# A change to a kernel

A Trainium2 kernel in Tile for eight cores. Each change is traced through the code before it is run; then its result is given, and at the end why.

## The inputs

From the reference program:

~~~python
D_MODEL = 2048
BATCH = 1
SEQ = 256
DEPTH = 1
D_FF = 5632
A_HEADS = 8
A_HEAD_DIM = 128
Q_LORA = 512
KV_LORA = 256
IDX_HEADS = 16
IDX_DIM = 128
TOPK_MAX = 256
Q_BLOCK = 128
B_HEADS = 8
B_HEAD_DIM = 128
CONV_WIDTH = 4
CHUNK = 64
B_WIDTH = B_HEADS * B_HEAD_DIM
D_MIX = A_HEADS * A_HEAD_DIM + B_WIDTH
IN_SPLITS = (Q_LORA, KV_LORA, IDX_DIM, IDX_HEADS, B_WIDTH, B_WIDTH, B_WIDTH, B_WIDTH, B_HEADS, B_HEADS)
D_IN = sum(IN_SPLITS)
DEEPNORM_ALPHA = (2.0 * DEPTH) ** 0.25
DEEPNORM_BETA = (8.0 * DEPTH) ** -0.25
EPS = 1e-6
kernel_name = 'hybrid_dsa_gdn_macaron_block'
~~~

The reference program's inputs, by name, type and shape, before any split over the cores:

~~~text
x: bfloat16 [1, 256, 2048]
ffn1_w_gate: bfloat16 [1, 2048, 5632]
ffn1_w_up: bfloat16 [1, 2048, 5632]
ffn1_w_down: bfloat16 [1, 5632, 2048]
ln1_g: bfloat16 [1, 2048]
ln1_b: bfloat16 [1, 2048]
w_in: bfloat16 [1, 2048, 5024]
q_norm_g: bfloat16 [1, 512]
kv_norm_g: bfloat16 [1, 256]
w_uq: bfloat16 [1, 512, 8, 128]
w_uk: bfloat16 [1, 8, 128, 256]
w_uv: bfloat16 [1, 8, 256, 128]
w_q_idx: bfloat16 [1, 512, 2048]
k_idx_ln_g: bfloat16 [1, 128]
k_idx_ln_b: bfloat16 [1, 128]
conv_w: bfloat16 [1, 4, 3072]
a_log: bfloat16 [1, 8]
dt_bias: bfloat16 [1, 8]
o_norm_g: bfloat16 [1, 128]
w_out: bfloat16 [1, 2048, 2048]
ln2_g: bfloat16 [1, 2048]
ln2_b: bfloat16 [1, 2048]
ffn2_w_gate: bfloat16 [1, 2048, 5632]
ffn2_w_up: bfloat16 [1, 2048, 5632]
ffn2_w_down: bfloat16 [1, 5632, 2048]
ln3_g: bfloat16 [1, 2048]
ln3_b: bfloat16 [1, 2048]
~~~

## The kernel

This version passes the check below. Parts that the changes do not touch are left out, as marked.

~~~python
from concourse import mybir
import concourse.bass as bass
A8 = ("core_a", "core_b", "hbm")
BF = mybir.dt.bfloat16
F32 = mybir.dt.float32
I32 = mybir.dt.int32
ALU = mybir.AluOpType
ACTF = mybir.ActivationFunctionType
AX = mybir.AxisListType
GROUPS = [list(range(8))]
ALPHA = 2.0 ** 0.25
EPS = 1e-6
# ... lines 13 to 26 left out
def kernel(tc, ins, outs):
    nc = tc.nc
    V, S, P, T, Q = nc.vector, nc.scalar, nc.gpsimd, nc.tensor, nc.sync
# ... lines 30 to 36 left out
    ):
        def psA(shape, dt=F32, name="psa"):
            return pp.tile(shape, dt, name=name, tag="A", bufs=3)
        def psG(shape, dt=F32, name="psg"):
            return pp.tile(shape, dt, name=name, tag="G", bufs=3)
        def psB(shape, dt=F32, name="psb"):
            return pp.tile(shape, dt, name=name, tag="B", bufs=2)
        class Arena:
# ... lines 45 to 47 left out
            def tile(self, shape, dt, name, at=None, tag=None):
                n = 1
                for v in shape[1:]:
                    n *= v
                n = (n * (2 if dt == BF else 4) + 31) // 32 * 32
                if at is None:
                    o = self.at
                    self.at += n
                else:
                    o = at if isinstance(at, int) else self.off[at]
                self.off[name] = o
                return ar.tile(shape, dt, name=name, tag=name, offset=o)
        ap = Arena()
        hhs = [ap.tile([128, 6, 2, 256], BF, "hh1"), None]
        zzs = [ap.tile([128, 4, 2, 128], F32, "zz1"), None, None]
        hT = ap.tile([128, 8, 16, 32], BF, "hT")
        h1 = ap.tile([128, 16, 32], F32, "h1")
        h2 = ap.tile([128, 16, 32], F32, "h2")
        kva = ap.tile([128, 8, 3, 32], F32, name="kva")
# ... lines 67 to 69 left out
        STAGE = ap.at
        class Comm:
            def __init__(self, *outs):
                self.cm = tc.collective(replica_groups=GROUPS, shared_outs=list(outs), sems=len(outs))
                self.cc = self.cm.__enter__()
                self.sems = list(self.cc.sems)
            def _go(self, dst, src, **kw):
                r = self.sems.pop(0)
                inc = self.cc.remote_dma_broadcast_einops(dst, src, remote_sem=r, **kw)
                self.cc.wait_inc(r, inc, acquire=[dst])
                if not self.sems:
                    self.cm.__exit__(None, None, None)
            def a2a(self, dst, src):
                self._go(dst, src, rearrange="R p S f -> S p R f")
            def allgather(self, dst, src):
                self._go(dst, src, repeat="R p f -> S p R f")
# ... lines 86 to 92 stand in the diff
            if depth and len(inflight) >= depth:
                tc.add_manual_dep(d.ins, inflight[-depth].ins.name, SYNC, reason="load depth")
            inflight.append(d)
            return d
        pid_q = Q.partition_id()
        pid_v = V.partition_id()
        xtok = ap.tile([128, 2, 2048], BF, name="xtok")
        xv = ins["x"][0].rearrange("(i p) d -> p i d", p=128)
        for c in range(4):
            eng = S if c % 2 else Q
            eng.dma_start(out=xtok[:, :, c * 512:(c + 1) * 512], in_=xv[:, :, c * 512:(c + 1) * 512])
        def ffn_weights(pref, dup, depth):
            wx = r1.tile([128, 16, 768], BF, name=pref + "wx", tag=pref + "wx", offset=0)
# ... lines 106 to 127 stand in the diff
        startup.__enter__()
        dxi = ap.tile([128, 128], I32, name="dxi")
        P.iota(dxi[:], pattern=[[1, 128]], base=0, channel_multiplier=-1)
        dx = ap.tile([128, 128], F32, name="dx")
        V.tensor_copy(dx[:], dxi[:])
        idf = cp.tile([128, 128], F32, name="idf")
        V.tensor_scalar(idf[:], dx[:], 0.0, None, ALU.is_equal)
        idb = cp.tile([128, 128], BF, name="idb")
        V.tensor_copy(idb[:], idf[:])
# ... lines 137 to 139 left out
        for kp in range(8):
            pt = psB([128, 2, 256], BF, name="xtp")
            for kk in range(2):
                k = kp * 2 + kk
                for i in range(2):
                    T.transpose(pt[:, kk, i * 128:(i + 1) * 128], xtok[:, i, k * 128:(k + 1) * 128], idb[:])
            (S.copy if kp % 2 else V.tensor_copy)(xT[:, kp * 2:kp * 2 + 2, :], pt[:])
        vec = ap.tile([128, 128], BF, name="vec")
        P.memset(vec[:], 0.0)
        row = 0
        vrow = {}
        for nm in ("ln1_g", "ln1_b", "ln2_g", "ln2_b", "ln3_g", "ln3_b", "q_norm_g", "kv_norm_g", "k_idx_ln_g", "k_idx_ln_b", "o_norm_g"):
            n = ins[nm].shape[1] // 128
            S.dma_start(out=vec[row:row + n, :], in_=ins[nm][0].rearrange("(k p) -> k p", p=128))
# ... lines 154 to 157 left out
        for s in range(3):
            S.dma_start(out=vec[row:row + 4, :], in_=ins["conv_w"][0][:, bass.ds(pid_s * 128 + 1024 * s, 128)])
            row += 4
        alog = cp.tile([128, 1], BF, name="alog")
        S.dma_start(out=alog[:], in_=ins["a_log"][:, :].to_broadcast([128, 1]))
        dtb = cp.tile([128, 1], BF, name="dtb")
        S.dma_start(out=dtb[:], in_=ins["dt_bias"][:, :].to_broadcast([128, 1]))
# ... lines 165 to 184 left out
        ones_b = cp.tile([128, 128], BF, name="ones_b")
        P.memset(ones_b[:], 1.0)
        ones_o = cp.tile([128, 128], BF, name="ones_o")
        P.memset(ones_o[:], 1.0 / 128)
        epsc = cp.tile([128, 1], F32, name="epsc")
# ... lines 190 to 192 left out
        onec = ones_f[:, 0:1]
        same = cp.tile([128, 128], F32, name="same")
# ... lines 195 to 214 left out
        rep = cp.tile([128, 128], F32, name="rep")
# ... lines 216 to 231 left out
        cm = cp.tile([128, 256], F32, name="cm")
        V.tensor_scalar(cm[:], dist[:], 0.0, NEG, ALU.is_lt, ALU.mult)
        biasA = cp.tile([128, 2, 256], F32, name="biasA")
# ... lines 235 to 239 left out
        diag = cp.tile([128, 12, 128], BF, name="diag")
# ... lines 241 to 251 left out
        def vcol(nm):
            r, n = vrow[nm]
            return vT[:, r:r + n]
# ... lines 255 to 258 left out
        def ffn(w, rhs, hl, emit, ks=tuple(range(16))):
            wx, wy, wd = w
            hh = hhs[0] if hl else ap.tile([128, 6, 2, 256], BF, "hh2", at="hh1")
            def group_mm(js, ps_new):
                pss = [ps_new([128, 2, 256], name="gu") for _ in js]
# ... lines 264 to 275 left out
            def hidden(j, ps):
                n = 128 if j < 5 else 64
                sg = rot.tile([128, 256], F32, name="sg", bufs=2)
# ... lines 279 to 288 left out
            for grp, new in (((0, 1, 2), psA), ((3, 4, 5), psG)):
                pss = group_mm(grp, new)
# ... lines 291 to 295 left out
            for c in range(4):
                for b in range(2):
                    ps = psB([128, 2, 256], name="dn")
                    for kk in range(2):
                        dt = c * 4 + b * 2 + kk
                        ds = slice(dt * 128, (dt + 1) * 128)
# ... lines 302 to 314 left out
        def ln_chunk(zz, i, pst):
            c, q0, q1 = CHUNKS[i]
            qs = slice(q0 * 32, q1 * 32)
            S.activation(zz[:, c, 1, qs], zz[:, c, 0, qs], ACTF.Square)
            T.matmul(pst[:, :, qs], ones_ln[:], zz[:, c, :, qs], start=(i == 0), stop=(i == 4), skip_group_check=True)
        def ln_chunk_b(zz, i, pst):
            c, q0, q1 = CHUNKS[i]
            qs = slice(q0 * 32, q1 * 32)
            zb = rot.tile([128, 2, 128], BF, name="zb", bufs=2)
            S.activation(zb[:, 1, qs], zz[:, c, 0, qs], ACTF.Square)
# ... lines 325 to 327 left out
        def ln_finish(zz, pst, g, b, epst, dests, wide=False):
            st = rot.tile([128, 2, 32], F32, name="st")
            if wide:
                V.tensor_reduce(st[:], pst[:].rearrange("p a (q t) -> p a t q", q=4), AX.X, ALU.add)
# ... lines 332 to 334 left out
            var = rot.tile([128, 32], F32, name="var")
            V.tensor_tensor(var[:], mu, mu, ALU.mult)
            V.tensor_tensor(var[:], st[:, 1, :], var[:], ALU.subtract)
            rs = rot.tile([128, 32], F32, name="rs")
            S.activation(rs[:], var[:], ACTF.Ln, bias=epst[:])
            S.activation(rs[:], rs[:], ACTF.Exp, scale=-0.5)
            u = rot.tile([128, 4, 4, 32], F32, name="zg", bufs=1)
            zc = zz[:, :, 0, :].rearrange("p c (q t) -> p c q t", q=4)
            def vec_(v, q0, q1, c0, c1):
# ... lines 344 to 349 stand in the diff
                    uu = u[:, c0:c1, q0:q1, :]
                    eng.tensor_tensor(uu, zc[:, c0:c1, q0:q1, :], tok(mu, *a), ALU.subtract)
                    eng.tensor_tensor(uu, uu, vec_(g, *a), ALU.mult)
# ... lines 353 to 358 stand in the diff
        zz1 = zzs[0]
        def chunk_bufs(dt, srcs, dsts, pre):
            ss, dd = [], []
            for i, (c, q0, q1) in enumerate(CHUNKS):
                ss.append(ap.tile([128, 8, q1 - q0, 32], dt, f"{pre}s{i}", at=srcs[i]))
                dd.append(ap.tile([128, 8, (q1 - q0) * 32], dt, f"{pre}d{i}", at=dsts[i]))
            return ss, dd
        def emitter(cm, ss, dd, zz, res, pst, stats):
            def emit(c, b, ps):
# ... lines 368 to 371 left out
                S.copy(src[:, :, o:o + 2, :].rearrange("p s k t -> p k s t"), ps[:].rearrange("p k (s t) -> p k s t", s=8))
                if b * 2 + 2 < q1:
                    return
                cm.a2a(dst[:], src[:].rearrange("p s k t -> p s (k t)"))
                red = rot.tile([128, 128], F32, name="red")
                n = (q1 - q0) * 32
                V.tensor_reduce(red[:, 0:n], dst[:].rearrange("p r f -> p f r"), AX.X, ALU.add)
                V.scalar_tensor_tensor(zz[:, c, 0, q0 * 32:q1 * 32], res[:, c * 4 + q0:c * 4 + q1, :].rearrange("p k t -> p (k t)"), 2.0 * ALPHA,
                                       red[:, 0:n], ALU.mult, ALU.add)
                stats(zz, i, pst)
            return emit
        t0, t1, t2 = ap.off["xtok"], ap.off["trl"], ap.off["xT"]
        rss, rsd = chunk_bufs(F32, (t2, t2 + 4096, t2, t2 + 4096, t2 + 6144), (t1, t1 + 4096, t0, t0 + 4096, t0 + 6144), "rs")
        cm1 = Comm(*[t[:] for t in rsd], hT[:].rearrange("p r k t -> p r (k t)"))
        pst1 = psA([128, 2, 128], name="pst1")
        emit1 = emitter(cm1, rss, rsd, zz1, xo, pst1, ln_chunk)
        ffn(f1, lambda k: xT[:, k, :], True, emit1)
        win = ins["w_in"][0]
        wab = wp.tile([128, 16, 16], BF, name="wab")
        load(in_=win[:, 5008:5024].rearrange("(k p) f -> p k f", p=128), out=wab[:])
        wuk = wp.tile([128, 8, 256], BF, name="wuk")
        load(out=wuk[:], in_=ins["w_uk"][0].rearrange("h d r -> d h r"))
        wlat = r1.tile([128, 16, 912], BF, name="wlat", offset=0)
        for kc in range(8):
            load(out=wlat[:, kc * 2:(kc + 1) * 2, :],
                 in_=win[kc * 256:(kc + 1) * 256, 0:912].rearrange("(k p) f -> p k f", p=128))
        wgdn = r1.tile([128, 4, 16, 128], BF, name="wgdn", offset=29184)
        def load_gdn(i, **kw):
# ... lines 400 to 407 stand in the diff
                       [(0, 4, h1hl[:, 0].rearrange("p (c q) t -> p c q t", q=4),
                         lambda: cm1.allgather(hT[:].rearrange("p r k t -> p r (k t)"), h1hl[:, 0].rearrange("p k t -> p (k t)")))], wide=True)
        ln_full(h1[:], u1, vcol("ln1_b"))
        cm2 = Comm(kva[:].rearrange("p r j t -> p r (j t)"), oaa[:], oba[:], md[:])
        gate = V.tensor_tensor(h1hl[:, 1], h1[:], h1hl[:, 0], ALU.subtract)
        wqi = r1.tile([128, 4, 2048], BF, name="wqi", offset=45568)
        for k in range(4):
            load(out=wqi[:, k, :], in_=ins["w_q_idx"][0][k * 128:(k + 1) * 128, :], after=gate)
# ... lines 416 to 427 stand in the diff
            for k in range(16):
                T.matmul(pl[0:m, j, :], wlat[:, k, j * 128:j * 128 + m], h1hl[:, :, k, :], start=(k == 0), stop=(k == 15))
        lhi = rot.tile([128, 8, 32], F32, name="lhi", tag="tmp2k", bufs=2)
        lat = ap.tile([128, 8, 32], F32, name="lat")
        S.copy(lhi[:, 0:7, :], pl[:, 0:7, 32:64])
        V.tensor_tensor(lat[:, 0:7, :], pl[:, 0:7, 0:32], lhi[:, 0:7, :], ALU.add)
        S.copy(lhi[0:16, 7, :], pl[0:16, 7, 32:64])
# ... lines 435 to 440 stand in the diff
        for k in range(2):
            T.matmul(pls[:, 1, :], o256[:], sq[:, 4 + k, :], start=False, stop=False, skip_group_check=True)
        T.matmul(pls[:, 2, :], o128[:], sq[:, 6, :], start=False, stop=False, skip_group_check=True)
        T.matmul(pls[:, 3, :], o128[:], lat[:, 6, :], start=False, stop=True, skip_group_check=True)
        kvx = ap.tile([128, 3, 32], F32, name="kvx")
# ... lines 446 to 449 left out
        V.tensor_tensor(lst[:, 2, :], lst[:, 2, :], sm[:, 0, :], ALU.subtract)
        S.activation(lst[:, 0:3, :], lst[:, 0:3, :], ACTF.Ln, bias=epsc[:])
        S.activation(lst[:, 0:3, :], lst[:, 0:3, :], ACTF.Exp, scale=-0.5)
        V.tensor_tensor(sm[:, 1, :], lat[:, 6, :], lst[:, 3, :], ALU.subtract)
        V.scalar_tensor_tensor(sm[:, 1, :], sm[:, 1, :], vcol("k_idx_ln_g"), lst[:, 2, :], ALU.mult, ALU.mult)
        V.tensor_scalar(kvx[:, 2, :], sm[:, 1, :], vcol("k_idx_ln_b"), None, ALU.add)
        for j in range(2):
            V.scalar_tensor_tensor(kvx[:, j, :], lat[:, 4 + j, :], vcol("kv_norm_g")[:, j:j + 1], lst[:, 1, :], ALU.mult, ALU.mult)
        cm2.allgather(kva[:].rearrange("p r j t -> p r (j t)"), kvx[:].rearrange("p j t -> p (j t)"))
        cq = ap.tile([128, 4, 32], F32, name="cq")
        V.tensor_tensor(cq[:], lat[:, 0:4, :], vcol("q_norm_g").unsqueeze(2).to_broadcast([128, 4, 32]), ALU.mult)
        V.tensor_tensor(cq[:], cq[:], lst[:, 0, :].unsqueeze(1).to_broadcast([128, 4, 32]), ALU.mult)
        cqhl = ap.tile([128, 4, 2, 32], BF, name="cqhl")
        V.tensor_copy(cqhl[:, :, 0, :], cq[:])
        V.tensor_tensor(cqhl[:, :, 1, :], cq[:], cqhl[:, :, 0, :], ALU.subtract)
        pw = psA([32, 16], name="pw")
# ... lines 466 to 488 stand in the diff
        gx = ap.tile([128, 2], F32, name="gx")
        V.tensor_scalar(gx[:], pgt[:, :, 0], dtf[:], None, ALU.add)
        ga = ap.tile([128, 2, 2], F32, name="ga")
        V.tensor_scalar(ga[:, 1, :], pgt[:, :, 1], -80.0, None, ALU.max)
        S.activation(ga[:, 0, :], gx[:], ACTF.Abs)
        S.activation(ga[:], ga[:], ACTF.Exp, scale=-1.0)
        S.activation(ga[:], ga[:], ACTF.Ln, bias=onec)
        gg = ap.tile([128, 2], F32, name="gg")
        V.scalar_tensor_tensor(gg[:], gx[:], 0.0, ga[:, 0, :], ALU.max, ALU.add)
        V.tensor_scalar(gg[:], gg[:], nexpa[:], None, ALU.mult)
        bt = ap.tile([128, 2], F32, name="bt")
        S.activation(bt[:], ga[:, 1, :], ACTF.Exp, scale=-1.0)
# ... lines 501 to 506 stand in the diff
        gc = ap.tile([128, 2, 2], F32, name="gc")
        V.tensor_copy(gc[:], pgc[:])
        ksc = ap.tile([128, 2, 2], F32, name="ksc")
        gcb = ap.tile([128, 2, 2], F32, name="gcb")
        V.tensor_tensor(gcb[:, 0, :], gc[:, 0, :], ga[:, 1, :], ALU.subtract)
        V.tensor_tensor(gcb[:, 1, :], gc[:, 1, :], gc[:, 0, :], ALU.subtract)
        S.activation(ksc[:], gcb[:], ACTF.Exp)
        pgr = psG([128, 2, 128], name="pgr")
        pgr2 = psG([128, 2, 128], name="pgr2")
        for i in range(2):
            T.matmul(pgr[:, i, :], gB[:, 0, i, :], tri[:], start=True, stop=True)
        for i in range(2):
            T.matmul(pgr2[:, i, :], gB[:, 0, i, :], tri[:], start=True, stop=False)
            T.matmul(pgr2[:, i, :], gB[:, 1, i, :], nidf[:], start=False, stop=True)
        eg = ap.tile([128, 2, 128], F32, name="eg")
        S.activation(eg[:], pgr[:], ACTF.Exp)
        uT = ap.tile([128, 3, 2, 128], F32, name="uT")
        for i in range(2):
            V.scalar_tensor_tensor(uT[:, 1, i, :], pgr2[:, i, :], gc[:, 0, i:i + 1], mT[:], ALU.subtract, ALU.add)
            V.scalar_tensor_tensor(uT[:, 2, i, :], pgr[:, i, :], gcb[:, 0, i:i + 1], mL[:], ALU.subtract, ALU.add)
            V.scalar_tensor_tensor(uT[:, 0, i, :], pgr[:, i, :], gc[:, 0, i:i + 1], mT[:], ALU.subtract, ALU.add)
        DT = ap.tile([128, 2, 2, 128], F32, name="DT")
        S.activation(DT[:], uT[:, 0:2], ACTF.Exp)
# ... lines 530 to 570 stand in the diff
            T.matmul(pKK[:, i, :], kn[:, cs], kn[:, cs], start=True, stop=True)
        AT = ap.tile([128, 2, 128], BF, name="AT")
        V.tensor_tensor(AT[:], pKK[:], DT[:, 1], ALU.mult)
        xt0 = DL
        V.tensor_tensor(xt0[:], pKK[:], DL[:], ALU.mult)
        ATl = ap.tile([128, 6, 2, 128], BF, name="ATl", at="uT")
        for b in range(6):
            (V if b == 0 else P).tensor_tensor(ATl[:, b], AT[:], lev[:, b, :].unsqueeze(1).to_broadcast([128, 2, 128]), ALU.mult)
        XX = ap.tile([128, 2, 2, 128], BF, name="XX")
# ... lines 580 to 586 stand in the diff
            Y = rot.tile([128, 2, 128], BF, name="Y")
# ... lines 588 to 593 stand in the diff
            for i in range(2):
                T.matmul(pZ[:, 1, i, :], Y[:, i, :], XX[:, 1, i, :], start=False, stop=(i == 1), skip_group_check=True)
            Xn = rot.tile([128, 2, 2, 128], BF, name="Xn")
            if b < 5:
                V.tensor_copy(Xn[:, 0], pZ[:, 0])
                S.copy(Xn[:, 1], pZ[:, 1])
# ... lines 600 to 619 stand in the diff
            T.transpose(ptk[:, 1, i, :], vv[:, i * 128:(i + 1) * 128], idb[:])
        kbe = ap.tile([128, 2, 128], BF, name="kbe")
        kd = ap.tile([128, 2, 128], BF, name="kd")
        vb = ap.tile([128, 2, 128], BF, name="vb")
        for i in range(2):
# ... lines 625 to 695 stand in the diff
                T.matmul(pq[:, h, :], wuq[:, k, h * 128:(h + 1) * 128], cqhl[:, k, :, :], start=(k == 0), stop=(k == 3))
        qf = ap.tile([128, 8, 32], F32, name="qf")
        tq2 = rot.tile([128, 8, 32], F32, name="tq2", tag="tmp2k", bufs=2)
        S.copy(tq2[:], pq[:, :, 32:64])
        V.tensor_tensor(qf[:], pq[:, :, 0:32], tq2[:], ALU.add)
# ... lines 701 to 706 stand in the diff
            pq = psA([128, 8, 64], name="pq")
            for h in range(8):
# ... lines 709 to 733 stand in the diff
            V.match_replace(sc[:], m8[:], sc[:], MARK)
        V.tensor_scalar(sc[:], sc[:], -2.0e38, NEG, ALU.is_gt, ALU.mult)
        V.tensor_tensor(att[:], att[:], sc[:].unsqueeze(1).to_broadcast([128, 2, 256]), ALU.add)
        nmx = ap.tile([128, 2], F32, name="nmx")
        V.tensor_reduce(nmx[:], att[:], AX.X, ALU.max, negate=True)
        pe = ap.tile([128, 2, 256], F32, name="pe", at="qi")
        ssum = ap.tile([128, 2], F32, name="ssum")
        for g in range(2):
            S.activation(pe[:, g, :], att[:, g, :], ACTF.Exp, bias=nmx[:, g:g + 1], accum_out=ssum[:, g:g + 1])
        V.reciprocal(ssum[:], ssum[:])
# ... lines 744 to 758 stand in the diff
                T.transpose(pT[:, st_, g * 128:(g + 1) * 128], pb[:, g, st_ * 128:(st_ + 1) * 128], idb[:])
        pTs = ap.tile([128, 2, 256], BF, name="pTs", at="qhl")
        V.tensor_copy(pTs[:], pT[:])
        po = psA([128, 2, 256], name="po")
        for j in range(2):
            for st_ in range(2):
                T.matmul(po[:, j, :], kvt[:, st_, j * 128:(j + 1) * 128], pTs[:, st_, :], start=(st_ == 0), stop=(st_ == 1))
        ol = ap.tile([128, 2, 256], BF, name="ol", at="qf")
        V.tensor_copy(ol[:], po[:])
        pov = psA([128, 8, 32], name="pov")
        for h in range(8):
            for j in range(2):
# ... lines 771 to 776 stand in the diff
        at_s = [STAGE + 8192 + o for o in (0, 2048, 4096, 6144, 7168)]
        rst, rsu = chunk_bufs(BF, at_s, [o + 8192 for o in at_s], "rt")
        oall = ap.tile([128, 2, 8, 256], BF, name="oall", at=STAGE + 24576)
        pm = [psB([128, 256], name=f"pm{j}") for j in range(2)]
# ... lines 781 to 787 left out
        ms = ap.tile([128, 8, 2, 32], F32, name="ms", at=STAGE + 2048)
        for j in range(2):
            (S.copy, V.tensor_copy)[j](ms[:, :, j, :], pm[j][:].rearrange("p (s t) -> p s t", s=8))
        cm2.a2a(md[:], ms[:].rearrange("p s j t -> p s (j t)"))
        cm3 = Comm(*[hT2[:, h].rearrange("p r k t -> p r (k t)") for h in range(2)], *[t[:] for t in rsu], oall[:, 0], oall[:, 1])
        zz2 = ap.tile([128, 4, 2, 128], F32, name="zz2", at="zz1")
        pst2 = psA([128, 2, 32], name="pst")
        V.scalar_tensor_tensor(zz2[:, :, 0, :], h1[:].rearrange("p (c k) t -> p c (k t)", c=4), ALPHA,
                               md[:].rearrange("p (c a) f -> p c (a f)", c=4), ALU.mult, ALU.add)
        for c in range(5):
            ln_chunk_b(zz2, c, pst2)
        h2b = ap.tile([128, 2, 8, 32], BF, name="h2b", at=STAGE)
        def send2(h):
            return lambda: cm3.allgather(hT2[:, h].rearrange("p r k t -> p r (k t)"), h2b[:, h].rearrange("p k t -> p (k t)"))
        u2 = ln_finish(zz2, pst2, vcol("ln2_g"), vcol("ln2_b"), epsc,
                       [(h * 2, h * 2 + 2, h2b[:, h].rearrange("p (c q) t -> p c q t", q=2), send2(h)) for h in range(2)])
        ln_full(h2[:], u2, vcol("ln2_b"))
        tc.keep_in_program_order(S.preload_act_table_set("silu_and_others"))
        zz3 = ap.tile([128, 4, 2, 128], F32, name="zz3", at="zz1")
        pst3 = psA([128, 2, 32], name="pst3")
# ... lines 808 to 826 left out
~~~

## The check

Each version is built for the chip and then run in the instruction-level simulator with its race detector on. The run must end, and the outputs must be finite and agree with the reference within bounds. A version can fail by a data race, a semaphore race, a deadlock, NaN or inf, wrong values, a read of memory that it has not written, or a refusal by the build. The simulator fills memory that was never written with NaN and refuses most reads of bytes that still belong to an earlier tile. Tile gives a tile its slot at its first write; tiles of one tag take their slots in the order in which the code first writes them, while other ready work may be reordered; a deadlock over slots is found when the kernel is built.

## Change 1, to the kernel above

~~~diff
--- before.py
+++ after.py
@@ -86,7 +86,7 @@
         SYNC = mybir.DependencyInfo(mybir.DependencyClass.Sync, mybir.DependencyReason.DATA)
         NOSYNC = mybir.DependencyInfo(mybir.DependencyClass.NoSync, mybir.DependencyReason.DATA)
         inflight = []
-        def load(depth=3, after=None, **kw):
+        def load(depth=2, after=None, **kw):
             d = Q.dma_start(**kw)
             if after is not None:
                 tc.add_manual_dep(d.ins, after.ins.name, SYNC, reason="load gate")
@@ -106,22 +106,43 @@
             wy = r1.tile([128, 16, 640], BF, name=pref + "wy", tag=pref + "wy", offset=24576)
             wd = r1.tile([128, 6, 2048], BF, name=pref + "wd", tag=pref + "wd", offset=45568)
             sg, su = [ins[pref + n][0].rearrange("(k p) f -> p k f", p=128) for n in ("_w_gate", "_w_up")]
-            for kc in range(4):
+            def ld_x(kc, part):
                 ks = slice(kc * 4, (kc + 1) * 4)
-                load(depth, out=wx[:, ks, 0:448], in_=sg[:, ks, 0:448])
-                load(depth, out=wy[:, ks, 256:640], in_=su[:, ks, 0:384])
-            for kc in range(4):
+                if part:
+                    load(depth, out=wx[:, ks, 448:768], in_=su[:, ks, 384:704])
+                else:
+                    load(depth, out=wx[:, ks, 0:448], in_=sg[:, ks, 0:448])
+            def ld_y(kc, part):
                 ks = slice(kc * 4, (kc + 1) * 4)
-                load(depth, out=wx[:, ks, 448:768], in_=su[:, ks, 384:704])
-                load(depth, out=wy[:, ks, 0:256], in_=sg[:, ks, 448:704])
+                if part:
+                    load(depth, out=wy[:, ks, 0:256], in_=sg[:, ks, 448:704])
+                else:
+                    load(depth, out=wy[:, ks, 256:640], in_=su[:, ks, 0:384])
             dsrc = ins[pref + "_w_down"][0]
-            for c in range(4):
+            def ld_d(c):
                 cs = slice(c * 512, (c + 1) * 512)
                 load(depth, out=wd[:, 0:3, cs], in_=dsrc[0:384, cs].rearrange("(k p) f -> p k f", p=128))
                 load(depth, out=wd[:, 3:5, cs], in_=dsrc[448:704, cs].rearrange("(k p) f -> p k f", p=128))
                 load(depth, out=wd[0:64, 5, cs], in_=dsrc[384:448, cs])
                 if dup:
                     load(depth, out=wd[64:128, 5, cs], in_=dsrc[384:448, cs])
+            q4 = range(4)
+            if dup:
+                for part in range(2):
+                    for kc in q4:
+                        ld_x(kc, part)
+                        ld_y(kc, part)
+                for c in q4:
+                    ld_d(c)
+            else:
+                for part in range(2):
+                    for kc in q4:
+                        ld_x(kc, part)
+                for c in q4:
+                    ld_d(c)
+                for part in range(2):
+                    for kc in q4:
+                        ld_y(kc, part)
             return wx, wy, wd
         f1 = ffn_weights("ffn1", True, 0)
         startup = tc.manual_schedule(engines={mybir.EngineType.DVE, mybir.EngineType.Activation, mybir.EngineType.Pool, mybir.EngineType.PE})
@@ -344,6 +365,8 @@
                 return v.rearrange("p (c q) -> p c q", q=4)[:, c0:c1, q0:q1].unsqueeze(3).to_broadcast([128, c1 - c0, q1 - q0, 32])
             def tok(v, q0, q1, c0, c1):
                 return v.unsqueeze(1).unsqueeze(1).to_broadcast([128, c1 - c0, q1 - q0, 32])
+            order = tc.manual_schedule(engines={mybir.EngineType.DVE, mybir.EngineType.Pool})
+            order.__enter__()
             for q0, q1, out, then in dests:
                 for eng, c0, c1 in ((P, 0, 1), (V, 1, 4)):
                     a = (q0, q1, c0, c1)
@@ -353,6 +376,7 @@
                     eng.tensor_tensor(uu, uu, tok(rs[:], *a), ALU.mult)
                     eng.tensor_tensor(out[:, c0:c1], uu, vec_(b, *a), ALU.add)
                 then()
+            order.__exit__(None, None, None)
             return u
         def ln_full(h, u, b):
             V.tensor_tensor(h, u[:].rearrange("p c q t -> p (c q) t"), b.unsqueeze(2).to_broadcast([128, 16, 32]), ALU.add)
@@ -400,8 +424,8 @@
             for kc in range(2):
                 load(out=wgdn[:, i, kc * 8:(kc + 1) * 8],
                      in_=win[kc * 1024:(kc + 1) * 1024, bass.ds(pid_q * 128 + (912 + 1024 * i), 128)].rearrange("(k p) f -> p k f", p=128), **kw)
-        for i in (1, 0, 2, 3):
-            load_gdn(i)
+        load_gdn(1)
+        load_gdn(2)
         ap.at = STAGE
         h1hl = ap.tile([128, 2, 16, 32], BF, name="h1hl")
         u1 = ln_finish(zz1, pst1, vcol("ln1_g"), vcol("ln1_b"), epsc4,
@@ -416,12 +440,16 @@
         wuq = r1.tile([128, 4, 1024], BF, name="wuq", offset=45568 + 16384)
         for k in range(2):
             load(out=wuq[:, k * 2:k * 2 + 2, :], in_=ins["w_uq"][0][k * 256:(k + 1) * 256].rearrange("(k p) h d -> p k (h d)", p=128), after=gate)
+        load_gdn(0)
+        load_gdn(3)
         wuv = wp.tile([128, 8, 2, 128], BF, name="wuv")
         for kc in range(2):
             load(out=wuv[:, kc * 4:(kc + 1) * 4], in_=ins["w_uv"][0][kc * 4:(kc + 1) * 4].rearrange("h (j p) d -> p h j d", p=128))
         wout = wp.tile([128, 16, 256], BF, name="wout")
         for kc in range(2):
             load(out=wout[:, kc * 8:(kc + 1) * 8], in_=ins["w_out"][0][kc * 1024:(kc + 1) * 1024].rearrange("(k p) f -> p k f", p=128))
+        pe_order = tc.manual_schedule(engines={mybir.EngineType.PE})
+        pe_order.__enter__()
         pl = psA([128, 8, 64], name="pl")
         for j in range(8):
             m = 128 if j < 7 else 16
@@ -435,6 +463,50 @@
         V.tensor_tensor(lat[0:16, 7, :], pl[0:16, 7, 0:32], lhi[0:16, 7, :], ALU.add)
         sq = ap.tile([128, 7, 32], F32, name="sq")
         S.activation(sq[:], lat[:, 0:7, :], ACTF.Square)
+        wsel = ap.tile([128, 16, 2], BF, name="wsel")
+        for i in range(2):
+            w = V.tensor_copy(wsel[:, :, i:i + 1], wab[:, :, bass.ds(pid_v + 8 * i, 1)])
+            tc.add_manual_dep(w.ins, gate.ins.name, NOSYNC, reason="after ln1")
+        pab = psG([2, 256], name="pab")
+        for k in range(16):
+            T.matmul(pab[:], wsel[:, k, :], hT[:, :, k, :], start=(k == 0), stop=(k == 15))
+        abs_ = ap.tile([2, 256], F32, name="abs_")
+        S.copy(abs_[:], pab[:])
+        def sigm(e, x):
+            S.activation(e, x, ACTF.Exp, scale=-1.0)
+            S.activation(e, e, ACTF.Ln, bias=onec)
+            S.activation(e, e, ACTF.Exp, scale=-1.0)
+        xpad = ap.tile([128, 3, 260], BF, name="xpad")
+        P.memset(xpad[:, :, 0:3], 0.0)
+        ee = ap.tile([128, 4, 256], F32, name="ee", at="hh1")
+        qk = ap.tile([128, 2, 256], F32, name="qk", at=ap.off["hh1"] + 4096)
+        sqk = ap.tile([128, 2, 256], BF, name="sqk")
+        rn = ap.tile([128, 2, 256], F32, name="rn", at="zz1")
+        qkn = ap.tile([128, 2, 256], BF, name="qkn")
+        vv = ap.tile([128, 256], BF, name="vv")
+        qn, kn = qkn[:, 0, :], qkn[:, 1, :]
+        def project(i):
+            pg = psG([128, 256], name="pg")
+            for k in range(16):
+                T.matmul(pg[:], wgdn[:, i, k, :], hT[:, :, k, :], start=(k == 0), stop=(k == 15))
+            return pg
+        def conv_in(s, pg):
+            S.copy(xpad[:, s, 3:259], pg[:])
+        def conv(s):
+            pc = psB([128, 256], name="pc")
+            for w in range(4):
+                T.matmul(pc[:], diag[:, s * 4 + w, :], xpad[:, s, w:w + 256], start=(w == 0), stop=(w == 3))
+            sigm(ee[:, s, :], pc[:])
+            o = qk[:, s, :] if s < 2 else vv[:]
+            V.tensor_tensor(o, ee[:, s, :], pc[:], ALU.mult)
+        def l2n(s):
+            S.activation(sqk[:, s, :], qk[:, s, :], ACTF.Square)
+            pq_ = psG([128, 256], name="pss")
+            T.matmul(pq_[:], ones_b[:], sqk[:, s, :], start=True, stop=True)
+            S.activation(rn[:, s, :], pq_[:], ACTF.Ln, bias=epsc[:])
+            S.activation(rn[:, s, :], rn[:, s, :], ACTF.Exp, scale=-0.5)
+            V.scalar_tensor_tensor(qkn[:, s, :], qk[:, s, :], 128.0 ** -0.5 if s == 0 else 1.0, rn[:, s, :], ALU.mult, ALU.mult)
+        conv_in(1, project(1))
         pls = psA([128, 4, 32], name="pls")
         for k in range(4):
             T.matmul(pls[:, 0, :], o512[:], sq[:, k, :], start=(k == 0), stop=False, skip_group_check=True)
@@ -466,23 +538,6 @@
         T.transpose(pw[:], lat[0:16, 7, :], idf[0:16, 0:16])
         wtk = ap.tile([32, 16], F32, name="wtk")
         V.tensor_copy(wtk[:], pw[:])
-        pw2 = psA([128, 16], name="pw2")
-        T.matmul(pw2[:], rep[0:32, :], wtk[:], start=True, stop=True)
-        wcol = ap.tile([128, 4], F32, name="wcol")
-        for hh_ in range(4):
-            V.tensor_copy(wcol[hh_ * 32:hh_ * 32 + 32, :], pw2[hh_ * 32:hh_ * 32 + 32, :].rearrange("p (g h) -> p g h", h=4)[:, :, hh_])
-        selw = ap.tile([128, 4, 128], F32, name="selw")
-        for g in range(4):
-            P.tensor_scalar(selw[:, g, :], rep[:], wcol[:, g:g + 1], None, ALU.mult)
-        wsel = ap.tile([128, 16, 2], BF, name="wsel")
-        for i in range(2):
-            w = V.tensor_copy(wsel[:, :, i:i + 1], wab[:, :, bass.ds(pid_v + 8 * i, 1)])
-            tc.add_manual_dep(w.ins, gate.ins.name, NOSYNC, reason="after ln1")
-        pab = psG([2, 256], name="pab")
-        for k in range(16):
-            T.matmul(pab[:], wsel[:, k, :], hT[:, :, k, :], start=(k == 0), stop=(k == 15))
-        abs_ = ap.tile([2, 256], F32, name="abs_")
-        S.copy(abs_[:], pab[:])
         pgt = psG([128, 2, 2], name="pgt")
         for i in range(2):
             T.matmul(pgt[:, i, :], abs_[:, i * 128:(i + 1) * 128], idf[0:2, 0:2], start=True, stop=True)
@@ -501,6 +556,15 @@
         gB = ap.tile([128, 2, 2, 128], F32, name="gB")
         V.tensor_copy(gB[:, 0], gg[:].unsqueeze(2).to_broadcast([128, 2, 128]))
         V.tensor_copy(gB[:, 1], ga[:, 1, :].unsqueeze(2).to_broadcast([128, 2, 128]))
+        conv(1)
+        pw2 = psA([128, 16], name="pw2")
+        T.matmul(pw2[:], rep[0:32, :], wtk[:], start=True, stop=True)
+        wcol = ap.tile([128, 4], F32, name="wcol")
+        for hh_ in range(4):
+            V.tensor_copy(wcol[hh_ * 32:hh_ * 32 + 32, :], pw2[hh_ * 32:hh_ * 32 + 32, :].rearrange("p (g h) -> p g h", h=4)[:, :, hh_])
+        selw = ap.tile([128, 4, 128], F32, name="selw")
+        for g in range(4):
+            P.tensor_scalar(selw[:, g, :], rep[:], wcol[:, g:g + 1], None, ALU.mult)
         pgc = psG([128, 2, 2], name="pgc")
         T.matmul(pgc[:, 0, :], tri[:], gg[:], start=True, stop=True)
         T.matmul(pgc[:, 1, :], same[:], gg[:], start=True, stop=True)
@@ -530,41 +594,21 @@
         DL = ap.tile([128, 2, 128], F32, name="DL")
         S.activation(DL[:], uT[:, 2], ACTF.Exp, scale=-1.0)
         P.tensor_tensor(DL[:], DL[:], m1[:].unsqueeze(1).to_broadcast([128, 2, 128]), ALU.mult)
-        def sigm(e, x):
-            S.activation(e, x, ACTF.Exp, scale=-1.0)
-            S.activation(e, e, ACTF.Ln, bias=onec)
-            S.activation(e, e, ACTF.Exp, scale=-1.0)
-        xpad = ap.tile([128, 3, 260], BF, name="xpad")
-        P.memset(xpad[:, :, 0:3], 0.0)
-        ee = ap.tile([128, 4, 256], F32, name="ee")
-        qk = ap.tile([128, 2, 256], F32, name="qk", at="gB")
-        sqk = ap.tile([128, 2, 256], BF, name="sqk")
-        rn = ap.tile([128, 2, 256], F32, name="rn")
-        qkn = ap.tile([128, 2, 256], BF, name="qkn")
-        vv = ap.tile([128, 256], BF, name="vv")
-        qn, kn = qkn[:, 0, :], qkn[:, 1, :]
-        def project(i):
-            pg = psG([128, 256], name="pg")
-            for k in range(16):
-                T.matmul(pg[:], wgdn[:, i, k, :], hT[:, :, k, :], start=(k == 0), stop=(k == 15))
-            return pg
-        def conv(s, pg):
-            S.copy(xpad[:, s, 3:259], pg[:])
-            pc = psG([128, 256], name="pc")
-            for w in range(4):
-                T.matmul(pc[:], diag[:, s * 4 + w, :], xpad[:, s, w:w + 256], start=(w == 0), stop=(w == 3))
-            sigm(ee[:, s, :], pc[:])
-            o = qk[:, s, :] if s < 2 else vv[:]
-            V.tensor_tensor(o, ee[:, s, :], pc[:], ALU.mult)
-        def l2n(s):
-            S.activation(sqk[:, s, :], qk[:, s, :], ACTF.Square)
-            pq_ = psG([128, 256], name="pss")
-            T.matmul(pq_[:], ones_b[:], sqk[:, s, :], start=True, stop=True)
-            S.activation(rn[:, s, :], pq_[:], ACTF.Ln, bias=epsc[:])
-            S.activation(rn[:, s, :], rn[:, s, :], ACTF.Exp, scale=-0.5)
-            V.scalar_tensor_tensor(qkn[:, s, :], qk[:, s, :], 128.0 ** -0.5 if s == 0 else 1.0, rn[:, s, :], ALU.mult, ALU.mult)
-        conv(1, project(1))
+        qi = ap.tile([128, 16, 32], F32, name="qi", at=ap.off["zz1"] + 2048)
+        tmpq = rot.tile([128, 16, 32], F32, name="tmpq", tag="tmp2k", bufs=2)
+        def q_half(half):
+            pq = psA([128, 8, 64], name="pq")
+            for hh_ in range(8):
+                h = half * 8 + hh_
+                for k in range(4):
+                    T.matmul(pq[:, hh_, :], wqi[:, k, h * 128:(h + 1) * 128], cqhl[:, k, :, :], start=(k == 0), stop=(k == 3))
+            hs = slice(half * 8, half * 8 + 8)
+            S.copy(tmpq[:, hs, :], pq[:, :, 32:64])
+            V.tensor_tensor(qi[:, hs, :], pq[:, :, 0:32], tmpq[:, hs, :], ALU.add)
+        q_half(0)
         l2n(1)
+        q_half(1)
+        conv_in(2, project(2))
         pKK = psG([128, 2, 128], name="pKK")
         for i in range(2):
             cs = slice(i * 128, (i + 1) * 128)
@@ -580,7 +624,7 @@
         idb2 = idb[:].unsqueeze(1).to_broadcast([128, 2, 128])
         V.tensor_tensor(XX[:, 0], idb2, xt0[:], ALU.subtract)
         V.tensor_tensor(XX[:, 1], idb2, ATl[:, 0], ALU.subtract)
-        def level(b, XX):
+        def level_y(b, XX):
             pY = psG([128, 2, 128], name="pY")
             for i in range(2):
                 T.matmul(pY[:, i, :], ATl[:, b, i, :], XX[:, 0, i, :], start=True, stop=True)
@@ -588,6 +632,9 @@
             S.activation(Y[:], pY[:], ACTF.Copy, scale=-1.0)
             pZ = psG([128, 2, 2, 128], name="pZ")
             T.matmul(pZ[:], idb[:], XX[:], start=True, stop=False, skip_group_check=True)
+            return Y, pZ
+        def level_z(b, XX, YZ):
+            Y, pZ = YZ
             if b < 5:
                 for i in range(2):
                     T.matmul(pZ[:, 0, i, :], XX[:, 1, i, :], Y[:, i, :], start=False, stop=False, skip_group_check=True)
@@ -600,20 +647,42 @@
             else:
                 V.tensor_copy(Xn[:, 1], pZ[:, 1])
             return Xn
-        conv(0, project(0))
-        XX = level(1, XX)
-        l2n(0)
-        pai = psG([128, 2, 128], name="pai")
-        for i in range(2):
-            cs = slice(i * 128, (i + 1) * 128)
-            T.matmul(pai[:, i, :], kn[:, cs], qn[:, cs], start=True, stop=True)
-        ai = ap.tile([128, 2, 128], BF, name="ai")
-        V.tensor_tensor(ai[:], pai[:], DT[:, 0], ALU.mult)
-        qd = ap.tile([128, 256], BF, name="qd")
-        P.tensor_tensor(qd[:], qn, eg[:].rearrange("p i c -> p (i c)"), ALU.mult)
-        XX = level(2, XX)
-        conv(2, project(2))
-        XX = level(3, XX)
+        rl = ap.tile([128, 4, 256], F32, name="rl")
+        pis = []
+        def idx(g):
+            if g % 2 == 0:
+                pis.append(psA([128, 2, 256], name="pi"))
+            T.matmul(pis[-1][:, g % 2, :], qi[:, g * 4:(g + 1) * 4, :], kva[:, :, 2, :], start=True, stop=True)
+            if g % 2 == 1:
+                S.activation(rl[:, g - 1:g + 1, :], pis[-1][:], ACTF.Relu)
+        sc = ap.tile([128, 256], F32, name="sc")
+        att = ap.tile([128, 2, 256], F32, name="att")
+        def score(g):
+            T.matmul(psc[:], selw[:, g, :], rl[:, g, :], start=(g == 0), stop=(g == 3))
+            if g == 3:
+                V.tensor_tensor(sc[:], psc[:], cm[:], ALU.add)
+        def logit(g):
+            pa = psA([128, 256], name="pa")
+            for r in range(2):
+                T.matmul(pa[:], ql[:, r, g * 4:(g + 1) * 4, :], kva[:, :, r, :], start=(r == 0), stop=(r == 1))
+            V.scalar_tensor_tensor(att[:, g, :], pa[:], 128.0 ** -0.5, biasA[:, g, :], ALU.mult, ALU.add)
+        idx(0)
+        idx(1)
+        conv(2)
+        yz = level_y(1, XX)
+        idx(2)
+        XX_ = level_z(1, XX, yz)
+        XX = XX_
+        idx(3)
+        yz = level_y(2, XX)
+        psc = psA([128, 256], name="psc")
+        score(0)
+        XX = level_z(2, XX, yz)
+        score(1)
+        yz = level_y(3, XX)
+        score(2)
+        XX = level_z(3, XX, yz)
+        score(3)
         ptk = psG([128, 2, 2, 128], BF, name="ptk")
         for i in range(2):
             T.transpose(ptk[:, 0, i, :], kn[:, i * 128:(i + 1) * 128], idb[:])
@@ -625,71 +694,9 @@
             V.tensor_scalar(kbe[:, i, :], ptk[:, 0, i, :], ksc[:, 0, i:i + 1], None, ALU.mult)
             S.activation(kd[:, i, :], ptk[:, 0, i, :], ACTF.Copy, scale=ksc[:, 1, i:i + 1])
             V.tensor_scalar(vb[:, i, :], ptk[:, 1, i, :], bt[:, i:i + 1], None, ALU.mult)
-        XX = level(4, XX)
-        sz = ap.tile([128, 256], F32, name="sz")
-        pz = project(3)
-        sigm(ee[:, 3, :], pz[:])
-        V.scalar_tensor_tensor(sz[:], ee[:, 3, :], vcol("o_norm_g"), pz[:], ALU.mult, ALU.mult)
-        XX = level(5, XX)
-        pval = psG([128, 2, 128], name="pval")
-        pkc = psG([128, 2, 128], name="pkc")
-        for i in range(2):
-            T.matmul(pkc[:, i, :], kbe[:, i, :], XX[:, 1, i, :], start=True, stop=True)
-            T.matmul(pval[:, i, :], XX[:, 1, i, :], vb[:, i, :], start=True, stop=True)
-        kcd = ap.tile([128, 2, 128], BF, name="kcd")
-        S.copy(kcd[:], pkc[:])
-        val = ap.tile([128, 2, 128], F32, name="val")
-        V.tensor_copy(val[:], pval[:])
-        vn = ap.tile([128, 2, 128], BF, name="vn")
-        V.tensor_copy(vn[0:64, 0, :], pval[0:64, 0, :])
-        poT = psB([128, 256], name="poT")
-        Sb = None
-        Sf = None
-        for n in range(4):
-            i, o = n // 2, 64 * (n % 2)
-            rr = slice(o, o + 64)
-            if n > 0:
-                pv_ = psG([128, 128], name="pvn")
-                T.matmul(pv_[rr, :], kcd[:, i, rr], Sb[:], start=True, stop=True)
-                V.tensor_tensor(vn[rr, i, :], val[rr, i, :], pv_[rr, :], ALU.subtract)
-                T.matmul(poT[:, n * 64:(n + 1) * 64], Sb[:], qd[:, n * 64:(n + 1) * 64], start=True, stop=False)
-            if n < 3:
-                pS = psG([128, 128], name="pS")
-                T.matmul(pS[:], kd[rr, i, :], vn[rr, i, :], start=True, stop=True)
-                Sb2 = rot.tile([128, 128], BF, name="Sb")
-                Sf2 = rot.tile([128, 128], F32, name="Sf")
-                if n == 0:
-                    V.tensor_copy(Sb2[:], pS[:])
-                    S.copy(Sf2[:], pS[:])
-                else:
-                    cd = eg[:, i, o + 63:o + 64]
-                    V.scalar_tensor_tensor(Sb2[:], Sf[:], cd, pS[:], ALU.mult, ALU.add)
-                    if n == 1:
-                        V.scalar_tensor_tensor(Sf2[:], Sf[:], cd, pS[:], ALU.mult, ALU.add)
-            T.matmul(poT[:, n * 64:(n + 1) * 64], vn[rr, i, :], ai[rr, i, rr], start=(n == 0), stop=True)
-            if n < 3:
-                Sb, Sf = Sb2, Sf2
-        so = ap.tile([128, 256], BF, name="so")
-        S.activation(so[:], poT[:], ACTF.Square)
-        pso = psG([128, 256], name="pso")
-        T.matmul(pso[:], ones_o[:], so[:], start=True, stop=True)
-        ro = ap.tile([128, 256], F32, name="ro")
-        S.activation(ro[:], pso[:], ACTF.Ln, bias=epsc[:])
-        S.activation(ro[:], ro[:], ACTF.Exp, scale=-0.5)
-        V.tensor_tensor(sz[:], poT[:], sz[:], ALU.mult)
-        ob = ap.tile([128, 256], BF, name="ob")
-        V.tensor_tensor(ob[:], sz[:], ro[:], ALU.mult)
-        qi = ap.tile([128, 16, 32], F32, name="qi")
-        tmpq = rot.tile([128, 16, 32], F32, name="tmpq", tag="tmp2k", bufs=2)
-        for half in range(2):
-            pq = psA([128, 8, 64], name="pq")
-            for hh_ in range(8):
-                h = half * 8 + hh_
-                for k in range(4):
-                    T.matmul(pq[:, hh_, :], wqi[:, k, h * 128:(h + 1) * 128], cqhl[:, k, :, :], start=(k == 0), stop=(k == 3))
-            hs = slice(half * 8, half * 8 + 8)
-            S.copy(tmpq[:, hs, :], pq[:, :, 32:64])
-            V.tensor_tensor(qi[:, hs, :], pq[:, :, 0:32], tmpq[:, hs, :], ALU.add)
+        yz = level_y(4, XX)
+        conv_in(0, project(0))
+        XX = level_z(4, XX, yz)
         pq = psA([128, 8, 64], name="pq")
         for h in range(8):
             for k in range(4):
@@ -701,6 +708,9 @@
         qhl = ap.tile([128, 8, 2, 32], BF, name="qhl")
         V.tensor_copy(qhl[:, :, 0, :], qf[:])
         V.tensor_tensor(qhl[:, :, 1, :], qf[:], qhl[:, :, 0, :], ALU.subtract)
+        yz = level_y(5, XX)
+        conv(0)
+        XX = level_z(5, XX, yz)
         ql = ap.tile([128, 2, 8, 32], F32, name="ql")
         tql = rot.tile([128, 2, 8, 32], F32, name="tql", tag="tmp2k", bufs=2)
         for r in range(2):
@@ -709,25 +719,85 @@
                 T.matmul(pq[:, h, :], wuk[:, h, r * 128:(r + 1) * 128], qhl[:, h, :, :], start=True, stop=True)
             S.copy(tql[:, r], pq[:, :, 32:64])
             V.tensor_tensor(ql[:, r], pq[:, :, 0:32], tql[:, r], ALU.add)
-        f2 = ffn_weights("ffn2", False, 3)
-        rl = ap.tile([128, 4, 256], F32, name="rl")
-        for g2 in range(2):
-            pi = psA([128, 2, 256], name="pi")
-            for gg in range(2):
-                g = g2 * 2 + gg
-                T.matmul(pi[:, gg, :], qi[:, g * 4:(g + 1) * 4, :], kva[:, :, 2, :], start=True, stop=True)
-            S.activation(rl[:, g2 * 2:g2 * 2 + 2, :], pi[:], ACTF.Relu)
-        psc = psA([128, 256], name="psc")
-        for g in range(4):
-            T.matmul(psc[:], selw[:, g, :], rl[:, g, :], start=(g == 0), stop=(g == 3))
-        sc = ap.tile([128, 256], F32, name="sc")
-        V.tensor_tensor(sc[:], psc[:], cm[:], ALU.add)
-        att = ap.tile([128, 2, 256], F32, name="att")
-        for g in range(2):
-            pa = psA([128, 256], name="pa")
-            for r in range(2):
-                T.matmul(pa[:], ql[:, r, g * 4:(g + 1) * 4, :], kva[:, :, r, :], start=(r == 0), stop=(r == 1))
-            V.scalar_tensor_tensor(att[:, g, :], pa[:], 128.0 ** -0.5, biasA[:, g, :], ALU.mult, ALU.add)
+        pval = psG([128, 2, 128], name="pval")
+        pkc = psG([128, 2, 128], name="pkc")
+        for i in range(2):
+            T.matmul(pkc[:, i, :], kbe[:, i, :], XX[:, 1, i, :], start=True, stop=True)
+            T.matmul(pval[:, i, :], XX[:, 1, i, :], vb[:, i, :], start=True, stop=True)
+        kcd = ap.tile([128, 2, 128], BF, name="kcd")
+        S.copy(kcd[:], pkc[:])
+        val = ap.tile([128, 2, 128], F32, name="val")
+        V.tensor_copy(val[:], pval[:])
+        vn = ap.tile([128, 2, 128], BF, name="vn")
+        V.tensor_copy(vn[0:64, 0, :], pval[0:64, 0, :])
+        l2n(0)
+        kvb = ap.tile([128, 2, 256], BF, name="kvb", at="h1hl")
+        for j in range(2):
+            P.tensor_copy(kvb[:, j, :].rearrange("p (r t) -> p r t", r=8), kva[:, :, j, :])
+        pk = psA([128, 2, 256], BF, name="pk")
+        for st_ in range(2):
+            for j in range(2):
+                T.transpose(pk[:, st_, j * 128:(j + 1) * 128], kvb[:, j, st_ * 128:(st_ + 1) * 128], idb[:])
+        kvt = ap.tile([128, 2, 256], BF, name="kvt")
+        S.copy(kvt[:], pk[:])
+        Sb = [None] + [ap.tile([128, 128], BF, name=f"Sb{n}") for n in range(1, 4)]
+        Sf = [None] + [ap.tile([128, 128], F32, name=f"Sf{n}") for n in range(1, 3)]
+        def chunk_rows(n):
+            return n // 2, slice(64 * (n % 2), 64 * (n % 2) + 64)
+        def state(n):
+            i, rr = chunk_rows(n)
+            pS = psG([128, 128], name="pS")
+            T.matmul(pS[:], kd[rr, i, :], vn[rr, i, :], start=True, stop=True)
+            if n == 0:
+                V.tensor_copy(Sb[1][:], pS[:])
+                S.copy(Sf[1][:], pS[:])
+                return
+            cd = eg[:, i, rr.stop - 1:rr.stop]
+            V.scalar_tensor_tensor(Sb[n + 1][:], Sf[n][:], cd, pS[:], ALU.mult, ALU.add)
+            if n == 1:
+                V.scalar_tensor_tensor(Sf[2][:], Sf[1][:], cd, pS[:], ALU.mult, ALU.add)
+        def newv(n):
+            i, rr = chunk_rows(n)
+            pv_ = psG([128, 128], name="pvn")
+            T.matmul(pv_[rr, :], kcd[:, i, rr], Sb[n][:], start=True, stop=True)
+            V.tensor_tensor(vn[rr, i, :], val[rr, i, :], pv_[rr, :], ALU.subtract)
+        state(0)
+        logit(0)
+        newv(1)
+        state(1)
+        logit(1)
+        newv(2)
+        pai = psG([128, 2, 128], name="pai")
+        for i in range(2):
+            cs = slice(i * 128, (i + 1) * 128)
+            T.matmul(pai[:, i, :], kn[:, cs], qn[:, cs], start=True, stop=True)
+        ai = ap.tile([128, 2, 128], BF, name="ai")
+        V.tensor_tensor(ai[:], pai[:], DT[:, 0], ALU.mult)
+        qd = ap.tile([128, 256], BF, name="qd")
+        P.tensor_tensor(qd[:], qn, eg[:].rearrange("p i c -> p (i c)"), ALU.mult)
+        state(2)
+        sz = ap.tile([128, 256], F32, name="sz")
+        pz = project(3)
+        sigm(ee[:, 3, :], pz[:])
+        V.scalar_tensor_tensor(sz[:], ee[:, 3, :], vcol("o_norm_g"), pz[:], ALU.mult, ALU.mult)
+        newv(3)
+        poT = psB([128, 256], name="poT")
+        for n in range(4):
+            i, rr = chunk_rows(n)
+            cs = slice(n * 64, (n + 1) * 64)
+            if n:
+                T.matmul(poT[:, cs], Sb[n][:], qd[:, cs], start=True, stop=False)
+            T.matmul(poT[:, cs], vn[rr, i, :], ai[rr, i, rr], start=(n == 0), stop=True)
+        so = ap.tile([128, 256], BF, name="so")
+        S.activation(so[:], poT[:], ACTF.Square)
+        pso = psG([128, 256], name="pso")
+        T.matmul(pso[:], ones_o[:], so[:], start=True, stop=True)
+        ro = ap.tile([128, 256], F32, name="ro")
+        S.activation(ro[:], pso[:], ACTF.Ln, bias=epsc[:])
+        S.activation(ro[:], ro[:], ACTF.Exp, scale=-0.5)
+        V.tensor_tensor(sz[:], poT[:], sz[:], ALU.mult)
+        ob = ap.tile([128, 256], BF, name="ob")
+        V.tensor_tensor(ob[:], sz[:], ro[:], ALU.mult)
         m8 = ap.tile([128, 8], F32, name="m8")
         for r in range(8):
             V.max(m8[:], sc[:])
@@ -744,15 +814,6 @@
         pb = ap.tile([128, 2, 256], BF, name="pb", at="sc")
         for g in range(2):
             V.tensor_scalar(pb[:, g, :], pe[:, g, :], ssum[:, g:g + 1], None, ALU.mult)
-        kvb = ap.tile([128, 2, 256], BF, name="kvb", at="h1hl")
-        for j in range(2):
-            P.tensor_copy(kvb[:, j, :].rearrange("p (r t) -> p r t", r=8), kva[:, :, j, :])
-        pk = psA([128, 2, 256], BF, name="pk")
-        for st_ in range(2):
-            for j in range(2):
-                T.transpose(pk[:, st_, j * 128:(j + 1) * 128], kvb[:, j, st_ * 128:(st_ + 1) * 128], idb[:])
-        kvt = ap.tile([128, 2, 256], BF, name="kvt")
-        S.copy(kvt[:], pk[:])
         pT = psA([128, 2, 256], BF, name="pT")
         for st_ in range(2):
             for g in range(2):
@@ -771,6 +832,8 @@
                 T.matmul(pov[:, h, :], wuv[:, h, j, :], ol[:, j, h * 32:(h + 1) * 32], start=(j == 0), stop=(j == 1))
         oa = ap.tile([128, 256], BF, name="oa")
         V.tensor_copy(oa[:], pov[:])
+        pe_order.__exit__(None, None, None)
+        f2 = ffn_weights("ffn2", False, 2)
         cm2.allgather(oaa[:], oa[:])
         cm2.allgather(oba[:], ob[:])
         hT2 = ap.tile([128, 2, 8, 8, 32], BF, name="hT2", at="hT")
~~~

### Trace

1. Hunks in order.
 - `load` default depth 3 to 2.
 - `ffn_weights` split into `ld_x`, `ld_y`, `ld_d`; with `dup` false the order is x, d, y.
 - `ln_finish`: manual schedule of DVE and Pool around the `dests` loop, which calls `then()`.
 - `load_gdn`: 1, 2 early; 0, 3 after `wuq`.
 - Manual schedule of PE opened before `pl`.
 - `wsel`, `pab`, `xpad`, `ee`, `qk`, `rn`, the helpers and `project(1)` moved before `pls`; `ee` and `qk` at `hh1`, `rn` at `zz1`.
 - `conv` split into `conv_in` and `conv`, with `pc` in tag B; `pw2`, `wcol`, `selw` later.
 - `qi` at `zz1`+2048; q halves before the levels, idx and score interleaved with them, logit with the state chain; `level` split into `level_y` and `level_z`.
 - State chain rewritten with `Sb1..3`, `Sf1..2`; `poT` batched at the end; `kvb`/`pk`/`kvt` earlier.
 - `pe_order` closed after `oa`; `f2` loads moved there with depth 2.

2. FFN loads. For f1, each kc of part 0 writes `wx[.., 0:448]` from gate 0:448 and `wy[.., 256:640]` from up 0:384. Part 1 writes `wx[.., 448:768]` from up 384:704 and `wy[.., 0:256]` from gate 448:704. These are the old slices in the old order. f2 issues the same slices reordered, so every byte is still covered. With `dup` false, `wd[64:128, 5]` stays unloaded as in the old function; the consumer's lines are partly left out, but that slice did not change.

3. Load chain. Load d waits for `inflight[-2]`. Order: wab, wuk, wlat, gdn1 x2, gdn2 x2, wqi x4 and wuq x2 (after `gate`), gdn0, gdn3, wuv, wout, f2. Could a PE wait close a ring through `gate`? `gate` is `h1 - h1hl[:, 0]`, fed by ln1 and FFN1 only. Every PE instruction inside `pe_order` is later than what feeds it. No ring.

4. r1 bytes. wlat 16·912·2 = 29184, so 0..29184; wgdn 29184..45568; wqi 45568..61952; wuq 61952..70144. f2: wx 0..24576, wy 24576..45056, wd 45568..70144. wx waits for `pl`, wd for the last `wqi`/`wuq` readers, wy for `project(3)`. All three readers come earlier in PE order than any FFN2 matmul, and no load ahead of them on the chain depends on FFN2. Issuing wy last suits the late `project(3)`.

5. Arena reuse. hh1 is 6·2·256·2 = 6144 B; `ee` takes 4096 and `qk` 2048 at +4096, filling it exactly. zz1 is 4·2·128·4 = 4096 B; `rn` takes the first 2048, `qi` the second. The last use of hh1 is FFN1's down product, and of zz1 the subtraction in ln1; both precede `hT`, which `project(1)` needs. `pe` at `qi` is 2048 B and follows `idx(3)` through `att` and `sc`. `zz2` at `zz1` and `hh2` at `hh1` come after. Does `qk`, no longer at `gB`, lose anything? No: `gB` keeps its own bytes. The stage area drops 4096+2048+2048 B and gains Sb 768 and Sf 1024, so it shrinks.

6. New-name order. `wab` loads before `wsel`; `onec`, `diag`, `ones_b` are set up earlier. `score` closes over `psc`, assigned before `score(0)`; `logit` closes over `ql`, filled before `logit(0)`. The old loop that rebound `gg` as an integer is gone; `gg` the tile is used only by `gB` and `pgc`. Closed.

7. Tag A, 3 slots, in PE order: pl, pls, pw, pw2, pq, pq, pi, pi, psc, pq, pq, pq, pk, pa, pa, pT, po, pov. Could `psc`, held over four scores, starve one? `score(0)` needs `rl` from idx 0 and 1, `score(2)` from idx 2 and 3, all issued already; no tag A tile is first written between `score(0)` and `score(3)`. The second `pi` is held only from `idx(2)` to the Relu after `idx(3)`; between them are `level_z(1)` on tag G and nothing on A. No ring.

8. Tag G, 3 slots: pab, pg, pgt, pgc, pgr, pgr2, pss, pg, pKK, then pY/pZ pairs. Level 4: pY4, pZ4, then pg of `project(0)`. That third slot was `ptk`'s, read by `kbe`, `kd`, `vb`, none of which waits for a later PE instruction. After level 5: pkc, pval, pss, pS0. pS0 can take a slot freed by the copy into `kcd` or by those into `val` and `vn`; its own operand needs `vn` anyway. Later pvn, pS, pvn, pai, pS, pg, pvn3, pso: `pz` is held while pvn3 runs, leaving other slots. No ring.

9. Tag B, 2 slots: pc(1), pc(2), pc(0), poT, pm0, pm1. Each pc is freed by Exp and the multiply. poT frees at the `sz` multiply. Closed.

10. Accumulation with splits. `level_y` opens pZ with `start=True` over the whole 2 KiB bank; `level_z` adds with `start=False`. Does the interleaved work clear its bits? The Trainium skill's PSUM page says `first_mm` clears only the bank it writes; idx, score, project and conv write other live tiles, hence other banks. In `pi`, the second start clears bits of a half that is already complete and never added to again.

11. State chain. `state(0)`: vn[0:64, 0] gives Sb1, Sf1. `newv(1)`: rows 64:128, i=0, Sb1. `state(1)`: cd at column 127 (rr.stop-1), the old o+63; gives Sb2, Sf2. `newv(2)`: rows 0:64, i=1. `state(2)`: cd at column 63, from Sf2, gives Sb3. `newv(3)` uses Sb3. Values match the old recurrence.

12. poT. Row tiles 0:64 and 64:128 write one bank: is that the collision the PSUM page warns of between different row tiles? The sequence is vn0 (rows 0:64), Sb1 (all rows), vn1 (64:128), Sb2 (all), vn2, Sb3, vn3. A full-height matmul sits between every two half-height ones and shares rows with each, and TensorE matmuls complete in program order, so no two disjoint row tiles run side by side. Each start=True falls after earlier columns are complete.

13. Small reads. `kvb` at `h1hl` is 1024 of 2048 B, written after `pl` and `gate`; `kva` is available since `idx(0)`. Tag tmp2k with 2 slots goes lhi, tmpq, tq2, tql; tmpq frees after the second q half, before tql. GpSimd's new placements read SBUF only.

14. The `order` schedule. Per dest Pool runs c 0:1, then DVE 1:4, then `then()`. Could a receive wait inside bind Pool before dest 1? For ln2, dest 0's send needs only dest 0 on every core, so the peers' data arrive without dest 1. For ln1, the last semaphore of cm1 runs `cm1.__exit__` inside the schedule; how the builder treats that is not printed. No cycle follows from the printed lines.

15. Cross-core: `idx(0)` makes PE wait for the `kva` gather, whose sender `kvx` needs the `pl` and `pls` matmuls, earlier in the same order on each core. `oaa` and `oba` keep their order.

16. Weighing. No definite fault emerged. The riskiest change is the fixed PE order against three G slots, closed by step 8, where every freeing reader is off PE and fed by earlier PE work. The riskiest new access is `ee`/`qk` over hh1, closed by the exact 6144-byte fit and hh1's last use before `hT`. The residual doubt is a slot cycle in lines left out or the nested exit. The forecast is that it passes.

Verdict before the run: it passes the check (chance of passing: 73 in 100).

### Result

The version failed with a data race.

~~~text
concourse.bass_interp.WorkerRaceCondition: Worker process crashed during simulation: 1 (exit code 1), 2 (exit code 1), 3 (exit code 1), 4 (exit code 1), 5 (exit code 1), 6 (exit code 1), 7 (exit code 1), 8 (exit code 1)
Worker 1 raised bass_rust.PsumBankConflict: PSUM bank conflict (core 0): PE WRITE(poT_1575) and the earlier PE WRITE(poT_1575) both use PSUM bank 0, partitions 0-31, and nothing orders them: the earlier instruction is PE instruction #1587 and engine PE is only synchronized with PE instructions through #1551. PSUM collision: two Tensor Engine matmuls from different row tiles (stationary operands at SBUF partitions 0 and 64, tiling mode 64x128) write the same PSUM bank quadrant (partitions 0-127 and 0-127) without ordering. The PE array runs different row tiles of one tiling mode concurrently; o [cut]
Prior Instruction I-1576 :  PE Matmult out=[dt.float32@poT_1575_set:[[256, 128], [1, 64]]] in=[dt.bfloat16@ai_1543_set:[[256, 64], [1, 64]], dt.bfloat16@vn_1495_set:[[256, 64], [1, 128]]] start_tensor_calc=True stop_tensor_calc=True tile_size=(64, 128) tile_position=(0, 0) ldweights=False  layer=timed_kernel
Current Instruction I-1578 :  PE Matmult out=[dt.float32@poT_1575_set+64:[[256, 128], [1, 64]]] in=[dt.bfloat16@ai_1543_set+16448:[[256, 64], [1, 64]], dt.bfloat16@vn_1495_set+16384:[[256, 64], [1, 128]]] start_tensor_calc=False stop_tensor_calc=True tile_size=(64, 128) tile_position=(64, 0) ldweights=False  layer=timed_kernel
Prior Instruction Traceback:
File "kernel.py", line 790, in kernel
T.matmul(poT[:, cs], vn[rr, i, :], ai[rr, i, rr], start=(n == 0), stop=True)
Current Instruction Traceback:
File "kernel.py", line
~~~

## Trying a fix

The message names I-1576 and I-1578, two PE writes to `poT_1575` in bank 0, from row tiles (0, 0) and (64, 0) of mode 64x128. They are the `vn`/`ai` matmuls of n=0 and n=1; PE is synchronized only through #1551, the earlier one is #1587. The old loop issued `poT` inside the recurrence: the next `vn` waited for a DVE subtract of a `pvn` product issued after the earlier `poT` matmul. The batched loop after `newv(3)` has every `vn` ready, so that wait is gone. Step 12 took the full-height matmul between them for an ordering; for the race detector it is none. A repair can separate the row tiles. One tag B tile per row tile keeps the batch; moving the products back would undo it. `pS` and `pvn` already have own tiles.

~~~diff
--- before.py
+++ after.py
@@ -782,13 +782,14 @@
         V.scalar_tensor_tensor(sz[:], ee[:, 3, :], vcol("o_norm_g"), pz[:], ALU.mult, ALU.mult)
         newv(3)
-        poT = psB([128, 256], name="poT")
+        poTs = [psB([128, 2, 64], name=f"poT{o}") for o in range(2)]
         for n in range(4):
             i, rr = chunk_rows(n)
             cs = slice(n * 64, (n + 1) * 64)
             if n:
-                T.matmul(poT[:, cs], Sb[n][:], qd[:, cs], start=True, stop=False)
-            T.matmul(poT[:, cs], vn[rr, i, :], ai[rr, i, rr], start=(n == 0), stop=True)
+                T.matmul(poTs[n % 2][:, i, :], Sb[n][:], qd[:, cs], start=True, stop=False)
+            T.matmul(poTs[n % 2][:, i, :], vn[rr, i, :], ai[rr, i, rr], start=(n == 0), stop=True)
         so = ap.tile([128, 256], BF, name="so")
-        S.activation(so[:], poT[:], ACTF.Square)
+        for o in range(2):
+            S.activation(so[:].rearrange("p (i o t) -> p i o t", o=2, t=64)[:, :, o, :], poTs[o][:], ACTF.Square)
         pso = psG([128, 256], name="pso")
         T.matmul(pso[:], ones_o[:], so[:], start=True, stop=True)
@@ -796,5 +797,7 @@
         S.activation(ro[:], pso[:], ACTF.Ln, bias=epsc[:])
         S.activation(ro[:], ro[:], ACTF.Exp, scale=-0.5)
-        V.tensor_tensor(sz[:], poT[:], sz[:], ALU.mult)
+        for o in range(2):
+            szo = sz[:].rearrange("p (i o t) -> p i o t", o=2, t=64)[:, :, o, :]
+            V.tensor_tensor(szo, poTs[o][:], szo, ALU.mult)
         ob = ap.tile([128, 256], BF, name="ob")
         V.tensor_tensor(ob[:], sz[:], ro[:], ALU.mult)
~~~

Even chunks, rows 0:64, now write only `poT0`, odd chunks, rows 64:128, only `poT1`; both are live, so they hold different banks. Within each, a full-height product alternates with one row tile, and the message objects only to tiles of one mode. Tag B's two slots are free after `pc` of `conv(2)` and `conv(0)`; `pm0` and `pm1` wait for the two multiplies. Each start clears bits of finished columns only. The remaining risk is a later fault that this one hid. Chance of passing: 82 in 100.

The patched version passed the check.

The patched version passed, which confirms that no two row tiles of one mode now write one bank unordered; it was not run on a chip. The patch cures the fault and keeps the batch. Both slots of tag B are now held until the two `sz` multiplies, so `pm0` too takes a slot that `sz` must free, where `pc` of `conv(0)` had left it one, and ACT and DVE each get one more instruction.

## Why change 1 failed

The deciding rule is in the message and on the Trainium skill's PSUM page: different row tiles may not access one bank at the same time, and software must order them. Queue order is not accepted.

Before the change, data kept that order: the `vn` operand of each trip came from a subtract on DVE that followed the previous trip's write into `poT`.

On a chip: the page records error 1004 for row tiles of one mode. Whether a full-height matmul between them serializes them was not run, so harm is unclear.

The trace in hindsight. Step 12 went wrong. It found the lines and the warning, then closed them: "A full-height matmul sits between every two half-height ones and shares rows with each, and TensorE matmuls complete in program order, so no two disjoint row tiles run side by side." It assumed that a shared-row matmul counts as ordering. The PSUM page puts the duty on software; completion in program order does not stop tiles overlapping while they run, as the TensorE page's packed matmuls do.

The comparison that would have shown it is in the diff. The removed loop had `V.tensor_tensor(vn[rr, i, :], val[rr, i, :], pv_[rr, :], ALU.subtract)` between the `vn` writes into `poT` of successive trips; the new loop follows `newv(3)` and has no other engine's work between them. The patched version keeps that loop and gives each row tile its own bank.

Step 16 then ranked the tag G slots and the `ee`/`qk` overlay as riskiest and omitted `poT`. The 6144-byte fit of `ee` and `qk` and the weight ranges recount correctly.

To carry over. When matmuls from different row tiles of one tiling mode write the same PSUM bank quadrant, check that a wait or an explicit drain orders the later one after the earlier, directly or through another engine, or give each row tile its own bank, for example; gathering them out of a recurrence can remove that wait, and a full-height matmul in between did not satisfy the checker here.
